# A change to a kernel

A Trainium2 kernel in Tile. Each change is traced through the code before it is run; then its result is given, and at the end why.

## The inputs

From the reference program:

~~~python
D_MODEL = 1024
BATCH = 1
SEQ = 1024
DEPTH = 1
EPS = 1e-6
CONV_WIDTH = 4
N_BRANCHES = 3
GMLP_WIDTH = D_MODEL
GMLP_GROUPS = 8
GMLP_GROUP_DIM = GMLP_WIDTH // GMLP_GROUPS
GMLP_CHUNK = 128
LRU_WIDTH = D_MODEL
LRU_HEADS = 8
LRU_HEAD_DIM = LRU_WIDTH // LRU_HEADS
LRU_C = 8.0
SSD_WIDTH = D_MODEL
SSD_HEAD_DIM = 64
SSD_HEADS = SSD_WIDTH // SSD_HEAD_DIM
SSD_GROUPS = 4
SSD_HEADS_PER_GROUP = SSD_HEADS // SSD_GROUPS
SSD_STATE = 128
SSD_CHUNK = 128
SSD_CONV_DIM = SSD_WIDTH + 2 * SSD_GROUPS * SSD_STATE
MLP_HIDDEN = 4 * D_MODEL
GMLP_IN = 2 * GMLP_WIDTH
LRU_IN = 2 * LRU_WIDTH
SSD_IN = SSD_WIDTH + SSD_CONV_DIM + SSD_HEADS
GATE_IN = N_BRANCHES * D_MODEL
D_IN = GMLP_IN + LRU_IN + SSD_IN + GATE_IN
SPLIT_POINTS = (GMLP_IN,
                GMLP_IN + LRU_IN,
                GMLP_IN + LRU_IN + SSD_WIDTH,
                GMLP_IN + LRU_IN + SSD_WIDTH + SSD_CONV_DIM,
                GMLP_IN + LRU_IN + SSD_IN)
~~~

The reference program's inputs, by name, type and shape:

~~~text
x: float32 [1, 1024, 1024]
norm_mix_g: float32 [1, 1024]
w_in: float32 [1, 1024, 10256]
b_gate: float32 [1, 3, 1024]
gmlp_ln_g: float32 [1, 1024]
gmlp_ln_b: float32 [1, 1024]
gmlp_w_s: float32 [1, 8, 128, 128]
gmlp_b_s: float32 [1, 8, 128]
lru_conv_w: float32 [1, 4, 1024]
lru_conv_b: float32 [1, 1024]
lru_w_r: float32 [1, 8, 128, 128]
lru_b_r: float32 [1, 1024]
lru_w_i: float32 [1, 8, 128, 128]
lru_b_i: float32 [1, 1024]
lru_lambda: float32 [1, 1024]
ssd_conv_w: float32 [1, 4, 2048]
ssd_conv_b: float32 [1, 2048]
ssd_dt_bias: float32 [1, 16]
ssd_a_log: float32 [1, 16]
ssd_d: float32 [1, 16]
ssd_norm_g: float32 [1, 1024]
w_branch_a: float32 [1, 1024, 1024]
w_branch_b: float32 [1, 1024, 1024]
w_branch_c: float32 [1, 1024, 1024]
w_out: float32 [1, 1024, 1024]
norm_mlp_g: float32 [1, 1024]
w_mlp_up: float32 [1, 1024, 4096]
w_mlp_down: float32 [1, 4096, 1024]
final_norm_g: float32 [1024]
~~~

## The kernel

This version passes the check below. Parts that the changes do not touch are left out, as marked.

~~~python
from contextlib import ExitStack
import concourse.bass as bass
import concourse.tile as tile
from concourse import mybir
from concourse._compat import with_exitstack
from concourse.masks import make_identity
F32 = mybir.dt.float32
F32R = mybir.dt.float32r
I32 = mybir.dt.int32
AF = mybir.ActivationFunctionType
ALU = mybir.AluOpType
ENG = mybir.EngineType
IN_ORDER = {ENG.PE, ENG.Activation}
P = 128
# ... lines 15 to 28 left out
def trunk_kernel(ctx: ExitStack, tc: tile.TileContext, x, norm_mix_g, w_in, b_gate, gmlp_ln_g, gmlp_ln_b,
                 gmlp_w_s, gmlp_b_s, lru_conv_w, lru_conv_b, lru_w_r, lru_b_r, lru_w_i, lru_b_i, lru_lambda,
# ... lines 31 to 38 left out
    rawp = ctx.enter_context(tc.tile_pool(name="raw", bufs=2))
    small = ctx.enter_context(tc.tile_pool(name="small", bufs=1))
    auxp = ctx.enter_context(tc.tile_pool(name="auxps", bufs=4, space=bass.MemoryType.PSUM))
# ... lines 42 to 51 left out
    lrup = vectors.enter_context(tc.tile_pool(name="lruw", bufs=1))
# ... lines 53 to 57 left out
    def act(shape=(P, T), dt=F32):
        return pools[0].tile(list(shape), dt, tag="act", name=nm("a"))
    def half_(shape=(P, HF), dt=F32):
        return halfp.tile(list(shape), dt, tag="half", name=nm("h"))
    def aux():
        return auxp.tile([P, HF], F32, tag="aux", name=nm("aux"))
# ... lines 64 to 75 left out
        raw = pool.tile([P, 2, HF], F32, tag="raw", name=nm("raw")) if pool else act((P, 2, HF))
# ... lines 77 to 139 left out
    def v_weights(bi, k2s=range(4), eng=None, cast=None):
# ... lines 141 to 143 left out
        for k2 in k2s:
# ... lines 145 to 149 left out
            else:
                for k in range(2):
                    hi, lo = half_(dt=F32R), half_(dt=F32R)
                    split(hi[:, :nt], lo[:, :nt], raw[:, k, :nt], eng, cast)
                    out_.append((hi[:, :nt], lo[:, :nt]))
        return out_
    X = Pairs(lambda shape, dt_: xp.tile(list(shape), dt_, tag="xn", name=nm("xn")))
# ... lines 157 to 228 left out
    with tc.manual_schedule():
        rows, v_ps, xt = [], [None] * NCH, [None] * NCH
        def row_load(c):
            rows.append(act())
# ... lines 233 to 360 left out
    ts(out=vh, in0=va, scalar1=0.5, scalar2=None, op0=ALU.mult)
    scw = const.tile([P, 64], F32, name="scw")
    ts(out=scw, in0=vb, scalar1=0.5, scalar2=None, op0=ALU.mult)
    nlam = const.tile([P, 8], F32, name="nlam")
    ts(out=nlam, in0=va[:, LAM:LAM + 8], scalar1=-1.0, scalar2=None, op0=ALU.mult)
    spl = const.tile([P, 8], F32, name="spl")
    softplus(spl, nlam)
    s1 = const.tile([P, 8], F32, name="s1")
    ts(out=s1, in0=spl, scalar1=-2.0, scalar2=None, op0=ALU.mult)
    s2 = const.tile([P, 8], F32, name="s2")
    ts(out=s2, in0=spl, scalar1=-4.0, scalar2=None, op0=ALU.mult)
    def position_weights():
        wps = [aux() for _ in range(2)]
        for i in range(8):
            nc.tensor.transpose(out=wps[i // 4][:, i % 4 * P:(i % 4 + 1) * P], in_=wT[:, i, :], identity=ident)
        wsum, one_r = [act((P, 2, HF), F32R) for _ in range(2)], act(dt=F32R)[:, :P]
        actv(one_r, ones, AF.Copy)
        for q in range(2):
            split(wsum[q][:, 0], wsum[q][:, 1], wps[q])
            actv(wT[:, q * 4:q * 4 + 4, :], wps[q].rearrange("p (c n) -> p c n", c=4), AF.Copy)
        yield
        for q in range(2):
            ps = aux()
            for i in range(2):
                mm(ps, one_r, wsum[q][:, i], start=(i == 0), stop=(i == 1))
            for i in range(4):
                g = q * 4 + i
                stt(out=bs[:, g, :], in0=ps[:, i * P:(i + 1) * P], scalar=vh[:, LNB + g:LNB + g + 1], in1=bs[:, g, :], op0=ALU.mult, op1=ALU.add)
    wv2 = v_weights(2)
    positions = position_weights()
    for c in range(NCH):
        v_chunk(1, wv1, c)
        if c in (2, 5):
            next(positions, None)
    sub = ALU.subtract
    def w4(shape=(P, T), dt=F32):
        return wp.tile(list(shape), dt, tag="w", name=nm("wt"))
    def r4(shape=(P, T), dt=F32):
        return rawp.tile(list(shape), dt, tag="raw", name=nm("rt"))
    def seventh(ps, lhs, rhs, new):
        n = 0
        for kk in range(4):
            for l, r in ((0, 0), (0, 1), (1, 0)):
                mm(ps, lhs[l][kk], rhs[r][kk], start=(new and n == 0), stop=(n == 11), skip_group_check=not new)
                n += 1
    class Weights:
        def __init__(self, src, col, new):
            self.new = new
            self.a, self.b = r4((P, KD, P)), act((P, KD, P))
            for t, c0 in ((self.a, col), (self.b, col + P)):
                nc.sync.dma_start(out=t, in_=src[:, c0:c0 + P].rearrange("(k p) e -> p k e", p=P))
            self.op = {}
        def both(self, names, t):
            hi, lo = self.new((P, KD, P), F32R), self.new((P, KD, P), F32R)
            split(hi, lo, t)
            for i, n in enumerate(names):
                self.op[n] = [[p[:, 4 * i + kk, :] for kk in range(4)] for p in (hi, lo)]
        def cast1(self):
            self.both(("A11", "A12"), self.a)
        def sums1(self):
            self.s12, self.s34 = act((P, KD, P)), act((P, KD, P))
            tt(out=self.s12[:, 0:4], in0=self.b[:, 0:4], in1=self.b[:, 4:8], op=ALU.add)
            tt(out=self.s34[:, 0:4], in0=self.a[:, 0:4], in1=self.b[:, 0:4], op=sub)
        def sums2(self):
            tt(out=self.s12[:, 4:8], in0=self.s12[:, 0:4], in1=self.a[:, 0:4], op=sub)
            tt(out=self.s34[:, 4:8], in0=self.a[:, 4:8], in1=self.s12[:, 4:8], op=sub)
        def cast12(self):
            self.both(("S1", "S2"), self.s12)
        def cast34(self):
            self.both(("S3", "S4"), self.s34)
        def cast22(self):
            t = act((P, KD, P), F32R)
            split(t[:, 0:4], t[:, 4:8], self.b[:, 4:8])
            self.op["A22"] = [[t[:, 4 * p + kk, :] for kk in range(4)] for p in range(2)]
    def wtile(src):
        raw = rawp.tile([P, KD, P], F32, tag="raw", name=nm("raw"))
        nc.sync.dma_start(out=raw, in_=src.rearrange("(k p) e -> p k e", p=P))
        hi = wp.tile([P, KD, P], F32R, tag="w", name=nm("wh"))
        lo = wp.tile([P, KD, P], F32R, tag="w", name=nm("wl"))
        actv(hi, raw, AF.Copy)
        actv(lo, hi.bitcast(F32), AF.Copy, scale=-1.0)
        nc.gpsimd.dma_start(out=lo, in_=raw, accum_op=ALU.add)
        return hi, lo
    queue, ready, pending = [], [], []
    def unit(src, a, post):
        queue.append((src, a, post))
    def later(gen):
        pending.append(gen)
    def step():
        for g_ in list(pending):
            try:
                next(g_)
            except StopIteration:
                pending.remove(g_)
    def ahead(n):
        while len(ready) < min(n, len(queue)):
            ready.append(wtile(queue[len(ready)][0]))
    def product(ps, w, a, ks, halves=(0, 1)):
        n = 3 * ks[0]
        for k in ks:
            for wi, ai in ((0, 0), (0, 1), (1, 0)):
                for h in halves:
                    mm(ps[:, hsl(h)], w[wi][:, k, :], a.rhs(ai, k, h), start=(n == 0), stop=(n == 3 * KD - 1))
                n += 1
    MID = 4
    def one_unit():
        ahead(AHEAD + 1)
        src, a, post = queue.pop(0)
        w = ready.pop(0)
        ps = mainp.tile([P, T], F32, tag="ps", name=nm("ps"))
        product(ps, w, a, range(MID))
        step()
        product(ps, w, a, range(MID, KD))
        post(ps)
    def run():
        while queue:
            one_unit()
    def unit_in(col, post):
        unit(w_in[:, col:col + P], X, post)
    def conv(dst, ps, taps, bias):
        actv(dst, ps, AF.Identity, scale=taps[3], bias=bias)
        for j in (1, 2, 3):
            stt(out=dst[:, j:], in0=ps[:, :T - j], scalar=taps[3 - j], in1=dst[:, j:], op0=ALU.mult, op1=ALU.add)
    yd = {b: dram.tile([KD, P, T], F32, name=f"y{b}_d") for b in "abc"}
    gd = [dram.tile([KD, P, T], F32, name=f"g{b}_d") for b in range(3)]
    yr_d = dram.tile([KD, P, T], F32, name="yr_d")
    hr_d = dram.tile([KD, P, T], F32, name="hr_d")
    dt = const.tile([P, NCH, 16], F32, name="dt")
    na = const.tile([P, 16], F32, name="na")
    adt = const.tile([P, NCH, 16], F32, name="adt")
    etot = const.tile([P, P], F32, name="etot")
    w2 = const.tile([P, NCH, 16], F32, name="w2")
    acs_d = dram.tile([2, P, P], F32, name="acs_d")
    acs_v = acs_d.rearrange("t (c h) l -> t c h l", h=16)
    def dt_stages():
        softplus(dt.rearrange("p c h -> p (c h)"), dtr.rearrange("p c h -> p (c h)"))
        tc.keep_in_program_order(actv(na, al, AF.Exp))
        ts(out=adt, in0=dt, scalar1=-1.0, scalar2=None, op0=ALU.mult)
        tt(out=adt, in0=adt, in1=na.unsqueeze(1).to_broadcast([P, NCH, 16]), op=ALU.mult)
        yield
        adt_f = adt.rearrange("p c h -> p (c h)")
        ps_a = aux()
        mm(ps_a[:, :P], tri, adt_f, start=True, stop=True)
        mm(ps_a[:, P:2 * P], ones, adt_f, start=True, stop=True)
        nc.vector.tensor_copy(out=acs, in_=ps_a[:, :P])
        actv(etot, ps_a[:, P:2 * P], AF.Exp)
        w2f = w2.rearrange("p c h -> p (c h)")
        tt(out=w2f, in0=ps_a[:, P:2 * P], in1=acs, op=ALU.subtract)
        actv(w2f, w2f, AF.Exp)
        tt(out=w2f, in0=w2f, in1=dt.rearrange("p c h -> p (c h)"), op=ALU.mult)
        yield
        ps_t = aux()
        nc.tensor.transpose(out=ps_t[:, :P], in_=acs, identity=ident)
        acsT = act((P, 2, P))
        nc.vector.tensor_copy(out=acsT[:, 0, :], in_=ps_t[:, :P])
        actv(acsT[:, 1, :], ps_t[:, :P], AF.Exp)
        nc.gpsimd.dma_start(out=acs_d.rearrange("t r l -> r t l"), in_=acsT)
        yield
    decays = dt_stages()
    next(decays)
    later(decays)
    def ssd_units(g):
        S = {}
        def xbc(key, ct):
            def post(ps):
                c = act()
                conv(c, ps, [scw[:, j * 16 + ct:j * 16 + ct + 1] for j in range(4)], vh[:, SCB + ct:SCB + ct + 1])
                t = act()
                actv(t, c, AF.Tanh)
                stt(out=c, in0=t, scalar=1.0, in1=c, op0=ALU.add, op1=ALU.mult)
                S[key] = c
                if key == "x1":
                    later(ssd_stages(g, S))
            unit_in(C_XBC + ct * P, post)
        xbc("b", 8 + g)
        xbc("c", 12 + g)
        xbc("x0", 2 * g)
        xbc("x1", 2 * g + 1)
    def ssd_stages(g, S):
        Bf, Cf, Xf = S["b"], S["c"], (S["x0"], S["x1"])
        hs = slice(4 * g, 4 * g + 4)
        Bt = act((P, NCH, P))
        xdt, xw, E, cb, pv, er = {}, {}, {}, {}, {}, {}
        def tok(c):
            return slice(c * P, (c + 1) * P)
        def chunks_into(q):
            return min(2, NCH - 1 - 2 * q)
        def rows_in(half):
            for q in (2 * half, 2 * half + 1):
                e = E[q] = act((P, 2, 4, P))
                for cc in range(2):
                    nc.gpsimd.dma_start(out=e[:, cc], in_=acs_v[0, 2 * q + cc, hs, :].partition_broadcast(P))
        def s1_(half):
            for j in range(2):
                t = er[half, j] = half_((P, 4, P))
                for h in range(2):
                    c0 = 4 * half + (half == 0)
                    nc.gpsimd.dma_start(out=t[64 * h:64 * h + 64, c0 - 4 * half:], in_=acs_v[1, c0:half * 4 + 4, 4 * g + 2 * j + h, :].partition_broadcast(64))
            for q in (2 * half, 2 * half + 1):
                ps = aux()
                for cc in range(2):
                    for j in range(2):
                        o = cc * 256 + j * P
                        nc.tensor.transpose(out=ps[:, o:o + P], in_=Xf[j][:, tok(2 * q + cc)], identity=ident)
                ev = ps.rearrange("p (c h d) -> p c h d", c=2, h=4)
                xdt[q], xw[q] = half_((P, 2, 4, 64)), half_((P, 2, 4, 64))
                tt(out=xdt[q], in0=ev, in1=dt[:, 2 * q:2 * q + 2, hs].unsqueeze(3).to_broadcast([P, 2, 4, 64]), op=ALU.mult)
                n = chunks_into(q)
                tt(out=xw[q][:, :n], in0=ev[:, :n], in1=w2[:, 2 * q:2 * q + n, hs].unsqueeze(3).to_broadcast([P, n, 4, 64]), op=ALU.mult)
            ps = aux()
            nt = 4 - half
            for i in range(nt):
                nc.tensor.transpose(out=ps[:, tok(i)], in_=Bf[:, tok(half * 4 + i)], identity=ident)
            actv(Bt[:, half * 4:half * 4 + nt, :], ps[:, :nt * P].rearrange("p (c n) -> p c n", c=nt), AF.Copy)
            cb[half] = aux()
            for i in range(4):
                c = half * 4 + i
                mm(cb[half][:, tok(i)], Bf[:, tok(c)], Cf[:, tok(c)], start=True, stop=True)
            cbm = half_((P, 4, P))
            tt(out=cbm, in0=cb[half].rearrange("p (c l) -> p c l", c=4), in1=tri.unsqueeze(1).to_broadcast([P, 4, P]), op=ALU.mult)
            for q in (2 * half, 2 * half + 1):
                e = E[q]
                for cc in range(2):
                    for h in range(4):
                        col = (2 * q + cc) * 16 + 4 * g + h
                        actv(e[:, cc, h, :], e[:, cc, h, :], AF.Relu, scale=-1.0, bias=acs[:, col:col + 1])
                actv(e, e, AF.Exp, scale=-1.0)
                for cc in range(2):
                    i = (2 * q + cc) % 4
                    tt(out=e[:, cc], in0=e[:, cc], in1=cbm[:, i].unsqueeze(1).to_broadcast([P, 4, P]), op=ALU.mult)
        def s2_(half):
            for q in (2 * half, 2 * half + 1):
                if q == 0:
                    pv[0] = half_((P, 2, 256))
                st = aux()
                for cc in range(chunks_into(q)):
                    mm(st[:, cc * 256:cc * 256 + 256], Bt[:, 2 * q + cc, :], xw[q][:, cc].rearrange("p h d -> p (h d)"), start=True, stop=True)
                for cc in range(chunks_into(q)):
                    c = 2 * q + cc
                    if cc == 1:
                        pv[q + 1] = half_((P, 2, 256))
                    dst = pv[(c + 1) // 2][:, (c + 1) % 2, :]
                    if c == 0:
                        nc.vector.tensor_copy(out=dst, in_=st[:, :256])
                        continue
                    for h in range(4):
                        col = c * 16 + 4 * g + h
                        o = slice(h * 64, h * 64 + 64)
                        stt(out=dst[:, o], in0=pv[q][:, cc, o], scalar=etot[:, col:col + 1],
                            in1=st[:, cc * 256 + h * 64:cc * 256 + h * 64 + 64], op0=ALU.mult, op1=ALU.add)
        def s3_(half):
            c0 = P * (half == 0)
            for j in range(2):
                yo, yi = aux(), aux()
                for i in range(c0 // P, 4):
                    c = half * 4 + i
                    mm(yo[:, tok(i)], pv[c // 2][:, c % 2, j * P:(j + 1) * P], Cf[:, tok(c)], start=True, stop=True)
                for i in range(4):
                    c = half * 4 + i
                    for h in range(2):
                        mm(yi[64 * h:64 * h + 64, tok(i)], xdt[c // 2][:, c % 2, 2 * j + h, :], E[c // 2][:, c % 2, 2 * j + h, :], start=True, stop=True)
                y, x_ = er[half, j].rearrange("p c l -> p (c l)"), Xf[j][:, hsl(half)]
                d = dcol[:, 2 * g + j:2 * g + j + 1]
                tt(out=y[:, c0:], in0=yo[:, c0:], in1=y[:, c0:], op=ALU.mult)
                tt(out=y[:, c0:], in0=yi[:, c0:], in1=y[:, c0:], op=ALU.add)
                if c0:
                    stt(out=y[:, :c0], in0=x_[:, :c0], scalar=d, in1=yi[:, :c0], op0=ALU.mult, op1=ALU.add)
                stt(out=y[:, c0:], in0=x_[:, c0:], scalar=d, in1=y[:, c0:], op0=ALU.mult, op1=ALU.add)
                nc.gpsimd.dma_start(out=yr_d[2 * g + j][:, hsl(half)], in_=y)
        rows_in(0)
        yield
        if g:
            yield
# ... lines 634 to 641 stand in the diff
        s1_(1)
        yield
        s2_(1)
        yield
        s3_(1)
    PLAIN = 6
    def lru_units(h):
        S = {}
        def post_x(ps):
# ... lines 651 to 658 stand in the diff
            for half in range(2):
                p_ = half_(dt=F32R), half_(dt=F32R)
                split(p_[0], p_[1], xb[:, hsl(half)])
                S["xs"].append(p_)
            if h < PLAIN:
                later(stages(False))
            else:
                v_group(h - PLAIN)
        def post_g(ps):
            S["g2"] = act()
            gelu2(S["g2"], ps, T)
            later(stages(True))
            if h == 7:
                later(mix(0))
        def stages(gated):
            if not gated:
                yield
            xb, w = S["xb"], S["w"]
            y = act()
            for half in range(2):
                tk = hsl(half)
                tri_ = []
                for q in range(2):
                    ps = aux()
                    for n, (wi, ai) in enumerate(((0, 0), (0, 1), (1, 0))):
                        mm(ps, w[wi][:, q * P:(q + 1) * P], S["xs"][half][ai], start=(n == 0), stop=(n == 2))
                    t = half_()
                    o = (LBR, LBI)[q] + h
                    actv(t, ps, AF.Tanh, scale=0.5, bias=vh[:, o:o + 1])
                    tri_.append(t)
                tr, ti = tri_
                m = half_()
                actv(m, tr, AF.Exp, scale=s2[:, h:h + 1], bias=s2[:, h:h + 1])
                actv(tr, tr, AF.Tanh, scale=s1[:, h:h + 1], bias=s1[:, h:h + 1])
                stt(out=m, in0=m, scalar=1.0, in1=tr, op0=ALU.add, op1=ALU.mult)
                stt(out=tr, in0=m, scalar=2.0, in1=m, op0=ALU.add, op1=ALU.mult)
                actv(m, m, AF.Identity, bias=1.0)
                actv(tr, tr, AF.Sqrt, scale=-1.0 / 16)
                stt(out=ti, in0=ti, scalar=1.0, in1=xb[:, tk], op0=ALU.add, op1=ALU.mult)
                tt(out=ti, in0=ti, in1=tr, op=ALU.mult)
                nc.vector.tensor_tensor_scan(out=y[:, tk], data0=m, data1=ti, initial=(0.0 if half == 0 else y[:, HF - 1:HF]),
                                             op0=ALU.mult, op1=ALU.add)
            if gated:
                tt(out=S["g2"], in0=y, in1=S["g2"], op=ALU.mult)
                nc.gpsimd.dma_start(out=yd["b"][h], in_=S["g2"])
            else:
                nc.gpsimd.dma_start(out=hr_d[h], in_=y)
        unit_in(C_XB + h * P, post_x)
        if h >= PLAIN:
            unit_in(C_GATE + h * P, post_g)
    v_of = {}
    def v_group(g):
        if g < 8:
            v_of[g] = act((P, NCH, P))
            nc.gpsimd.dma_start(out=v_of[g], in_=vn_d[:, g * P:(g + 1) * P].rearrange("(c p) d -> p c d", p=P))
    ya = {}
    def mix(g):
        vg = v_of.pop(g)
        y = ya[g] = act()
        for half in range(2):
            ps = aux()
            for i in range(4):
                mm(ps[:, i * P:(i + 1) * P], vg[:, half * 4 + i, :], wT[:, g, :], start=True, stop=True)
            stt(out=y[:, hsl(half)].rearrange("p (c t) -> p c t", t=P), in0=ps.rearrange("p (c t) -> p c t", t=P),
                scalar=vh[:, LNG + g:LNG + g + 1], in1=bs[:, g, :].unsqueeze(1).to_broadcast([P, 4, P]), op0=ALU.mult, op1=ALU.add)
        yield
    def gmlp_unit(g):
        def post(ps):
            u2, y = act(), ya.pop(g)
            gelu2(u2, ps, T)
            tt(out=y, in0=y, in1=u2, op=ALU.mult)
            nc.gpsimd.dma_start(out=yd["a"][g], in_=y)
            if g + 1 < 8:
                later(mix(g + 1))
            v_group(g + 2)
            if g == 0:
                later(x_forms())
            elif g == 5:
                later(first_pair())
        unit_in(C_U + g * P, post)
    XF = {n: [[X.rhs(part, 4 * kh + kk, th) for kk in range(4)] for part in range(2)]
          for n, kh, th in (("B11", 0, 0), ("B21", 1, 0), ("B22", 1, 1), ("T3", 0, 1))}
    def x_forms():
# ... lines 742 to 744 left out
        for kp in range(2):
# ... lines 746 to 753 left out
            third.append(act((P, 2, 4, P)))
# ... lines 755 to 775 left out
        assert not queue
# ... lines 777 to 780 left out
    def actx():
        return actx_pool[0].tile(list(two), F32, tag="actx", name=nm("x"))
    class Pair:
# ... lines 784 to 801 left out
        def done(self, half):
            if self.kind == "t":
                nc.gpsimd.dma_start(out=self.part(gd[self.br], half), in_=self.o[half])
            else:
                later({"z": self.post_z, "g": self.post_g}[self.kind](half))
# ... lines 807 to 833 left out
            r, q = y[:, 0], y[:, 1]
            actv(r, vs, AF.Sqrt, scale=1.0 / 256, bias=eps4)
            yield
            nc.vector.reciprocal(out=r, in_=r)
            yield
            tt(out=q, in0=r, in1=r, op=ALU.mult)
            stt(out=q, in0=vs, scalar=256 * 4.0 * EPS, in1=q, op0=ALU.add, op1=ALU.mult)
            yield
            ts(out=q, in0=q, scalar1=-0.5 / 256, scalar2=1.5, op0=ALU.mult, op1=ALU.add)
            tt(out=r, in0=r, in1=q, op=ALU.mult)
            yield
            for b in range(2):
                col = SNG + self.e + b
                stt(out=o[:, b], in0=o[:, b], scalar=va[:, col:col + 1], in1=r, op0=ALU.mult, op1=ALU.mult)
            nc.gpsimd.dma_start(out=self.part(yd["c"], half), in_=o)
        def p1(self):
            self.b1 = gps.tile([P, HF], F32, tag="gps", name=nm("gps"))
            self.mul(self.b1, "A11", "B11", True)
            self.o[0] = act(two)
            actv(self.o[0][:, 0], self.b1, AF.Copy)
        def p2(self):
            b0 = gps.tile([P, HF], F32, tag="gps", name=nm("gps")) if prev else aux()
            self.mul(b0, "A12", "B21", True)
            tt(out=self.o[0][:, 0], in0=b0, in1=self.o[0][:, 0], op=ALU.add)
        def p5(self):
            self.b2 = aux()
            self.mul(self.b2, "S1", "T1", True)
            self.o[1] = act(two)
            actv(self.o[1][:, 1], self.b2, AF.Copy)
            self.gate(0, 0)
            self.rows(1)
        def p6(self):
            self.mul(self.b1, "S2", "T2", False)
            actv(self.o[1][:, 0], self.b1, AF.Copy)
        def p3(self):
            self.mul(self.b2, "S4", "B22", False)
            tt(out=self.o[1][:, 0], in0=self.b2, in1=self.o[1][:, 0], op=ALU.add)
        def p7(self):
            self.mul(self.b1, "S3", "T3", False)
            tt(out=self.o[1][:, 1], in0=self.b1, in1=self.o[1][:, 1], op=ALU.add)
            for b in range(2):
                self.gate(1, b)
            self.done(1)
            self.rows(0)
        def p4(self):
            self.mul(self.b1, "A22", "T4", False)
            self.gate(0, 1, self.b1)
            self.done(0)
    pairs = [(br, e) for br in (2, 1, 0) for e in range(0, KD, 2)]
    pairs = [("t",) + p_ for p_ in pairs]
    for i in range(3):
        pairs.insert(5 * i + 1, ("z", 0, 2 * i))
        pairs.insert(5 * i + 4, ("g", 0, 2 * i))
    pairs.insert(15, ("z", 0, 6))
    cur = []
    def first_pair():
        z = Pair(*pairs.pop(0))
        cur.append(z)
        yield
        z.w.cast1()
        z.w.sums1()
        z.w.sums2()
        yield
        z.w.cast12()
    for r, heads in enumerate(((0, 1), (2, 3), (4, 5), (6, 7))):
        ssd_units(r)
        for h in heads:
            lru_units(h)
    for g in range(8):
        gmlp_unit(g)
    ahead(AHEAD)
    v_block(2, wv2)
    vn_d = dram.tile([T, D], F32, name="vn_d")
    for c in range(NCH):
        st = sm(12, "bst")
        for i in range(2):
            nc.vector.bn_stats(out=st[:, 6 * i:6 * i + 6], in_=v2[c][:, hsl(i)])
        mv = sm(2, "bmv")
        nc.vector.bn_aggr(out=mv, in_=st.rearrange("p (a b) -> p a b", b=6))
        rs = sm(1, "lrs")
# ... lines 914 to 922 stand in the diff
    late, more = [], []
    def act3(shape=(P, T), dt=F32):
        return late[0].tile(list(shape), dt, tag="act3", name=nm("b"))
    def act1(shape=(P, T), dt=F32):
        return more[0].tile(list(shape), dt, tag="act1", name=nm("c"))
    BRANCHES = (("c", 2, w_branch_c), ("b", 1, w_branch_b), ("a", 0, w_branch_a))
    ORDER = (("A12", "B21"), ("A11", "B11"), ("S1", "T1"), ("S4", "B22"), ("S2", "T2"), ("S3", "T3"), ("A22", "T4"))
    NM = len(BRANCHES) * len(ORDER)
    L, R, OP, gate_in, merged, prior, mps, defer = {}, {}, {}, {}, {}, {}, {}, {}
    last = []
    M = Pairs(act3)
    def w_view(b, name, h):
        eh, kh = int(name[1]) - 1, int(name[2]) - 1
        r0 = kh * HF + 256 * h
        return BRANCHES[b][2][0][r0:r0 + 256, hsl(eh)].rearrange("(k p) e -> p k e", p=P)
    def y_view(b, name, h):
        kh, th = int(name[1]) - 1, int(name[2]) - 1
        return yd[BRANCHES[b][0]][4 * kh + 2 * h:4 * kh + 2 * h + 2, :, hsl(th)].rearrange("k p t -> p k t")
    def w_load(b, name, new, key=None):
        L[b, key or name] = [new(two) for _ in range(2)]
        for h, t in enumerate(L[b, key or name]):
            nc.sync.dma_start(out=t, in_=w_view(b, name, h))
    def y_load(b, name):
        R[b, name] = [act1(two) for _ in range(2)]
        for h, t in enumerate(R[b, name]):
            nc.sync.dma_start(out=t, in_=y_view(b, name, h))
    def y_first(b, new):
        R[b, "first"] = [new(two, F32R) for _ in range(2)]
        for h, t in enumerate(R[b, "first"]):
            nc.sync.dma_start(out=t.bitcast(F32), in_=y_view(b, "B21", h))
    def gate_load(b, eh, th):
        for j in range(2):
            t = gate_in[b, eh, th, j] = act(two)
            e = 4 * eh + 2 * j
            nc.scalar.dma_start(out=t, in_=gd[BRANCHES[b][1]][e:e + 2, :, hsl(th)].rearrange("e p t -> p e t"))
    def add_into(out_, in_):
        nc.gpsimd.dma_start(out=out_, in_=in_, accum_op=ALU.add)
    def sums_load(b):
        w_load(b, "A21", w4, "S")
        for h in range(2):
            add_into(L[b, "S"][h], w_view(b, "A22", h))
    def op_new(b, i, side):
        if b == 0 and i == 0:
            return act
        if i == 0:
            return act3 if side == 0 else act1
        if b == 2:
            return {(2, 1): act, (4, 1): act, (5, 1): act1, (6, 0): act, (6, 1): act1}.get((i, side), act3)
        return act3
    def make(b, i, s):
        side, h = (s // 2) ^ (i == 3), s % 2
        new = op_new(b, i, side)
        pr = OP.setdefault((b, i), ([], []))[side]
        if side == 0:
            src = L[b, ("A12", "A11", "S", "A12", "S", "A21", "A22")[i]][h]
            hi, lo = new(two, F32R), new(two, F32R)
            split(hi, lo, src)
            if i == 2:
                actv(src, src, AF.Copy, scale=-1.0)
                add_into(src, L[b, "A11"][h])
                for k in range(2 * h):
                    add_into(L[b, "A12"][k], L[b, "S"][k])
            elif i == 4:
                t = L[b, "A21"][h]
                tt(out=t, in0=L[b, "A11"][h], in1=t, op=sub)
        elif i == 0:
            lo = R[b, "first"][h]
            hi = new(two, F32R)
            split(hi, lo, lo.bitcast(F32))
        else:
            hi, lo = new(two, F32R), new(two, F32R)
            split(hi, lo, R[b, ("", "B11", "B11", "B22", "B11", "B12", "B21")[i]][h])
            r = lambda name: R[b, name][h]
            if i == 1:
                tt(out=r("B11"), in0=r("B12"), in1=r("B11"), op=sub)
            elif i == 3:
                tt(out=r("B11"), in0=r("B11"), in1=r("B22"), op=sub)
                tt(out=r("B12"), in0=r("B22"), in1=r("B12"), op=sub)
            elif i == 4:
                tt(out=r("B21"), in0=r("B21"), in1=r("B11"), op=ALU.add)
        pr.append((hi, lo))
# ... lines 1004 to 1036 left out
    def finish(b, r, q, j, t):
# ... lines 1038 to 1049 left out
        else:
# ... lines 1051 to 1053 left out
            else:
                last.append(lambda: to_operand(q, j, t))
    def collect(b, r, p, ps):
# ... lines 1057 to 1062 left out
        q, of = {1: ((0, 0), 0), 4: ((0, 1), 3), 5: ((1, 1), 2), 6: ((1, 0), None)}[r]
        g = gate_in[b, q[0], q[1], j]
        if of is None:
            stt(out=g[:, s], in0=g[:, s], scalar=1.0, in1=ps, op0=ALU.add, op1=ALU.mult)
        else:
            t = prior[b, of, j]
# ... lines 1069 to 1105 left out
    actx_pool.append(gx.enter_context(tc.tile_pool(name="actx", bufs=4, reuse_waits="tile")))
    z, prev = cur.pop(), None
    with tc.manual_schedule():
        z.w.cast22()
        while z:
# ... lines 1111 to 1113 left out
            step()
            z.p2()
            if prev:
                step()
# ... lines 1118 to 1124 left out
            step()
# ... lines 1126 to 1130 left out
            step()
# ... lines 1132 to 1138 left out
            step()
# ... lines 1140 to 1144 left out
            step()
# ... lines 1146 to 1148 left out
            step()
            prev, z = z, nxt
    assert not pending
    gx.close()
    for n in list(XF):
# ... lines 1154 to 1156 left out
    more.append(mixers.enter_context(tc.tile_pool(name="act1", bufs=12, reuse_waits="tile")))
    normed.close()
    late.append(ctx.enter_context(tc.tile_pool(name="act3", bufs=16, side="right", reuse_waits="tile")))
    with tc.manual_schedule():
# ... lines 1161 to 1169 left out
    with tc.manual_schedule():
# ... lines 1171 to 1182 left out
    def residual(c):
        h = act()
        nc.scalar.dma_start(out=h, in_=x[c * P:(c + 1) * P, :])
        H.append(h)
# ... lines 1187 to 1200 left out
    with tc.manual_schedule():
# ... lines 1202 to 1244 left out
    def form(name, ts_, new):
        pr = []
        for t in ts_:
            hi, lo = new((P, 2, HF), F32R), new((P, 2, HF), F32R)
            split(hi, lo, t)
            pr.append((hi, lo))
# ... lines 1251 to 1342 left out
    def dn_prepare(n):
# ... lines 1344 to 1352 left out
        for h in range(2):
# ... lines 1354 to 1357 left out
            w.append((hi, lo))
# ... lines 1359 to 1372 left out
        for h in range(2):
            hi, lo = act3((P, 2, HF), F32R), act3((P, 2, HF), F32R)
            split(hi, lo, rows[h])
            u.append((hi, lo))
# ... lines 1377 to 1403 left out
    def plain_weights():
        pr = []
        for b in range(2):
# ... lines 1407 to 1409 left out
            pr.append((t, hi, lo))
# ... lines 1411 to 1422 left out
    with tc.manual_schedule():
        xns, weights = [], {}
        for c in range(NCH):
# ... lines 1426 to 1431 left out
            xns.append(norm_scale(H[c]))
# ... lines 1433 to 1574 left out
        def out_half(c, nb, eng, queue):
# ... lines 1576 to 1580 left out
            queue.dma_start(out=out[c * P:(c + 1) * P, hsl(nb)], in_=o)
# ... lines 1582 to 1642 left out
_INS = ['x', 'norm_mix_g', 'w_in', 'b_gate', 'gmlp_ln_g', 'gmlp_ln_b', 'gmlp_w_s', 'gmlp_b_s', 'lru_conv_w',
        'lru_conv_b', 'lru_w_r', 'lru_b_r', 'lru_w_i', 'lru_b_i', 'lru_lambda', 'ssd_conv_w', 'ssd_conv_b',
# ... lines 1645 to 1647 left out
def kernel(**inputs):
# ... lines 1649 to 1655 left out
    for name in _INS:
        a = _np.ascontiguousarray(inputs[name])
        arrays[f"in_{name}_dram"] = a
        args.append(nc.dram_tensor(f"in_{name}_dram", a.shape, _mybir.dt.from_np(a.dtype), kind="ExternalInput").ap())
    for i, (shape, dtype) in enumerate(_OUTS):
        dt = _mybir.dt.from_np(_np.dtype(dtype))
        args.append(nc.dram_tensor(f"out_{i}_dram", shape, dt, kind="ExternalOutput").ap())
# ... lines 1663 to 1666 left out
~~~

## The check

Each version is built for the chip and then run in the instruction-level simulator with its race detector on. The run must end, and the outputs must be finite and agree with the reference within bounds. A version can fail by a data race, a semaphore race, a deadlock, NaN or inf, wrong values, a read of memory that it has not written, or a refusal by the build. The simulator fills memory that was never written with NaN and refuses most reads of bytes that still belong to an earlier tile. Tile gives a tile its slot at its first write; tiles of one tag take their slots in the order in which the code first writes them, while other ready work may be reordered; a deadlock over slots is found when the kernel is built. The race detector takes semaphore waits and drains, with what follows from them, as order. Queue order serves between TensorE's matmuls and transposes, except in the row-tile case below; on another engine it does not order a compute instruction's write after an earlier compute instruction's read, whatever the distance. It also counts as data races, when nothing orders them, two engines on one PSUM bank and 32-partition quadrant, reads included; two matmuls from different row tiles of one tiling mode into one bank and quadrant; and two Pool instructions in which different Q7 cores both read or both write the same 16 partitions, the cores being counted from each operand's start partition. A wait on an engine's compute instruction covers its earlier compute instructions. Most reads of SBUF or PSUM bytes last written under another tensor's name are refused, padding included.

## Change 1, to the kernel above

~~~diff
--- before.py
+++ after.py
@@ -634,8 +634,8 @@
         yield
         s1_(0)
         yield
+        s2_(0)
         rows_in(1)
-        s2_(0)
         yield
         s3_(0)
         yield
@@ -651,8 +651,8 @@
             xb = S["xb"] = act()
             conv(xb, ps, [va[:, LCW + j * 8 + h:LCW + j * 8 + h + 1] for j in range(4)], va[:, LCB + h:LCB + h + 1])
             wraw = lrup.tile([P, 256], F32, tag="lr", name=nm("lr"))
-            tc.keep_in_program_order(nc.sync.dma_start(out=wraw[:, :P], in_=lru_w_r[0, h]))
-            tc.keep_in_program_order(nc.sync.dma_start(out=wraw[:, P:], in_=lru_w_i[0, h]))
+            nc.sync.dma_start(out=wraw[:, :P], in_=lru_w_r[0, h])
+            nc.sync.dma_start(out=wraw[:, P:], in_=lru_w_i[0, h])
             S["w"] = [lrup.tile([P, 256], F32R, tag=f"lw{i}", name=nm("lw")) for i in range(2)]
             split(S["w"][0], S["w"][1], wraw)
             S["xs"] = []
@@ -914,9 +914,10 @@
         rsqrt_col(rs, mv[:, 1:2], 1.0, 4.0 * EPS)
         ts(out=v2[c], in0=v2[c], scalar1=mv[:, 0:1], scalar2=rs, op0=ALU.subtract, op1=ALU.mult)
         nc.gpsimd.dma_start(out=vn_d[c * P:(c + 1) * P, :], in_=v2[c])
-    run()
-    while pending:
-        step()
+    with tc.manual_schedule():
+        run()
+        while pending:
+            step()
     wide.close()
     gatep = ExitStack()
     gps = gatep.enter_context(tc.tile_pool(name="gateps", bufs=4, space=bass.MemoryType.PSUM, reuse_waits="tile"))
~~~

### Trace

1. The hunks, in order.
   - `ssd_stages`: `rows_in(1)` moves behind `s2_(0)`. It touches `E[2]`, `E[3]` (tag act), Pool-queue DMAs from `acs_d`, and `st` (tag aux).
   - `post_x`: the two `wraw` loads (tag `lr`, one slot) lose `tc.keep_in_program_order`.
   - Tail: `run()` and the `pending` loop go under `tc.manual_schedule()`. All mixer units are affected: tags act, half, aux, ps, w, raw, `lr`, `lw0`, `lw1`.

2. The `rows_in` move. Does `s2_(0)` need `E[2]` or `E[3]`? It reads `Bt`, `xw`, `pv` and `etot` and writes `st` and `pv`. `E[2]` is first used in `s1_(1)`, two yields later. `s2_` takes no act tile, so the act order is unchanged. Is `acs_d` written first? `decays` has three stages left at most and steps at units 0, 1 and 2. `ssd_stages(0)` joins after unit 3 and first loads at unit 4. Closed.

3. The `wraw` loads. Both write disjoint halves of one tile, `[:, :P]` and `[:, P:]`, and `split` reads the whole tile. Tile tracks both writes and supplies the waits. The manual block encloses `post_x`, so program order holds for these loads anyway. No race comes from dropping the two calls.

4. The manual block fixes the issue order to the code's order, so tags with few slots need a walk. `lrup` has `bufs=1`, so `lw0` and `lw1` each have one slot. Who frees them? The readers are `mm(ps, w[wi][:, q * P:(q + 1) * P], ...)` in `stages`, reached through `later(stages(False))`.

5. Units of round 0: 0 b, 1 c, 2 x0, 3 x1, 4 xb of head 0, 5 xb of head 1, 6 b of group 1. `one_unit` does half a product, `step()`, the other half, then `post`.
   - Unit 4: its step runs `rows_in(0)`. Its post runs `split(S["w"][0], S["w"][1], wraw)` for head 0 and appends `stages(False)`.
   - Unit 5: its step runs `s1_(0)` (g is 0) and the first `next` of head 0's `stages`, which meets `if not gated: yield` and emits nothing. Its post writes head 1's `lw0` and `lw1`.
   - Unit 6: its step runs `s2_(0)`, `rows_in(1)`, then head 0's `stages`, whose matmuls are the last readers of head 0's `lw0` and `lw1`.

   So in code order the first write of head 1's `lw` tiles precedes the reads that free their only slots.

6. Can the engines still get through? PE runs ahead into unit 6 if its weights are ready. `s2_(0)` takes two aux banks, for q = 0 and q = 1, and VectorE empties them through `tensor_copy` and `stt`. Head 0's `stages` then need four aux tiles (2 halves by 2 q), each emptied by `actv(t, ps, AF.Tanh, ...)`. `auxp` has `bufs=4`.
   - Where `split` puts `hi` on ScalarE, ScalarE stands at head 1's `lw0` write, ahead of those Tanh reads.
   - Where `split` puts `lo` on VectorE, VectorE stands at head 1's `lw1` write, ahead of the `st` copies.
   
   The `st` tiles then hold two banks, half 0 takes the other two, and half 1's matmuls find none. Those matmuls are what would free `lw0` and `lw1`. The circle closes.

7. Why did the earlier version get through? There VectorE's ready `st` copies could be taken ahead of the blocked `lw` write, so four banks came free. `IN_ORDER` names PE and Activation, but no printed line uses it, and `run()` stood under no manual block. `split`'s body is left out, so its engines are an inference. If allocation follows the code globally, step 5 alone leaves no free `lw0` slot.

8. Later trips. Heads 2 and 3 repeat this at units 10 to 12. Heads 6 and 7 have `post_g` units, and `stages(True)` has no leading yield, so head 6's matmuls come in the unit after its `post_g`, which is head 7's xb unit, before that unit's post. The trouble lies with even plain heads.

9. Other tags. `wtile` frees its raw slot inside its own code, and `ya` and `v_of` hold few act tiles. `vn_d` is written before `run()`, so the `v_group` reads follow it. The bufs of act, half and w are in lines left out.

10. Weighing: the first two hunks close at steps 2 and 3. The manual order puts a write of a one-slot tile ahead of the previous tile's readers, with the aux banks too few to pass it. The forecast is a deadlock over slots found at the build. The remaining doubt is the unseen `split`.

Verdict before the run: it deadlocks (chance of passing: 14 in 100).

### Result

The version deadlocked.

~~~text
DeadlockException: Deadlock detected!
Tile lw_283_2054 (needed by I-2056, InstActivation from kernel.py::106) is waiting for a slot of tag 'lw0' of pool 'lruw' (bufs=1); all of that tag's slots are held by lw_271_1978.
Tile raw_341_2373 (needed by I-2374, InstDMACopy from kernel.py::437) is waiting for a slot of tag 'raw' of pool 'raw' (bufs=2); all of that tag's slots are held by raw_289_2066, raw_317_2235.
Tile aux_305_2158 (needed by I-2159, InstMatmult from kernel.py::684) is waiting for a slot of tag 'aux' of pool 'auxps' (bufs=4); all of that tag's slots are held by aux_295_2104, aux_298_2113, aux_301_2122, aux_302_2128.
If the tiles on a line above must be live at the same time, raise bufs= for their tag or give some of them another tag.
  line 1664, in kernel: with _tile.TileContext(nc) as tc:
~~~

## Trying a fix

Step 5 found it. lw_283_2054 is a later head's lw0 tile, and lw_271_1978 the previous head's, still holding the slot. The leading yield in stages delays the releasing matmuls past the next post_x; running them one step earlier needs no extra slot.

~~~diff
--- before.py
+++ after.py
@@ -672,6 +672,4 @@
                 later(mix(0))
         def stages(gated):
-            if not gated:
-                yield
             xb, w = S["xb"], S["w"]
             y = act()
@@ -704,4 +702,5 @@
             else:
                 nc.gpsimd.dma_start(out=hr_d[h], in_=y)
+            yield
         unit_in(C_XB + h * P, post_x)
         if h >= PLAIN:
~~~

Head 0's matmuls now come in unit 5's step, before head 1's split, so lw0 and lw1 are free in code order. The final yield keeps stages a generator. Head 0's xb and its four half tiles also end before head 1's begin, which lowers the load on act and half. The risk is another inversion in left-out lines, such as x_forms or Pair, that the manual order exposes only after this one is gone. Chance of passing: 77 in 100.

The patched version passed the check.

The run confirms that moving the yield of `stages` is enough with the manual block kept; it tested neither of the other two hunks alone, and the patched version was not run on a chip. The patch cures the fault: the matmuls that release `lw0` and `lw1` now precede the next head's split. All three hunks stay. It gives up the one-unit delay of the plain heads' `stages`. No other printed place needs mending.

## Why change 1 failed

The rule is that of the message and of `bufs`: in a fixed order, the readers that free a slot must be able to run before the write that waits for it. Before the change, ready work could be reordered around that write.

Counting tile names puts the jam in unit 6, in `s1_(0)` of group 0. It takes aux_295 and aux_298 (X transposes), aux_301 (B transposes) and aux_302 (`cb[half] = aux()`). That is all of `bufs=4`, and aux_305 is the first gate product of head 0.

ScalarE stands at head 1's `lw0` write, ahead of the `actv(Bt[...` that empties aux_301. The `tt` reads of the other three are likely stuck on VectorE behind `split`'s second half. So the write waits for head 0's matmuls, these wait for an aux slot, and the aux readers wait behind the write. raw_341 is a consequence: raw_289's cast is queued behind the same write.

On a chip. The build stops while the instructions are being ordered, so no program exists and nothing reaches a chip.

The trace in hindsight. Steps 4 and 5 decided it: head 1's `lw0` write precedes head 0's last reads, and the patched version passed once that order was turned round. The message shows that `hi` runs on ScalarE.

Step 5 is false in "its step runs `s1_(0)` (g is 0)": the hunk's first line is another bare `yield`, so unit 5 emits nothing there. "Its step runs `s2_(0)`, `rows_in(1)`" is false too: unit 6 runs `s1_(0)`.

Step 6 is false in "The `st` tiles then hold two banks" and "half 1's matmuls find none": `s1_(0)` holds all four, and half 0's first product finds none.

Step 8 is false in "Heads 2 and 3 repeat this": the `lw` order recurs, but group 1's `s1_(0)` falls in unit 13, after head 2's matmuls in unit 12.

Step 7 is false in "VectorE's ready `st` copies could be taken ahead": the earlier version has the same yields, so there too unit 6 emits `s1_(0)`'s tiles and no `st`.

Steps 6 and 7 rested on the body of `split`, left out.

To carry over. When a manual schedule is put around generator-stepped code, walk every yield and, for each tag, check whether the write that needs a slot again precedes the readers that free it. Where it does, count the slots that those readers need themselves against what is still held when they come.
